# A change to a kernel

A Trainium2 kernel in Tile. Each change is traced through the code before it is run; then its result is given, and at the end why.

## The inputs

From the reference program:

~~~python
D_MODEL = 1024
BATCH = 1
SEQ = 512
DEPTH = 1
MIX_A = D_MODEL // 2
MIX_B = D_MODEL - MIX_A
CHUNK = 128
A_GROUPS = 4
A_GROUP_DIM = MIX_A // A_GROUPS
B_HEAD_DIM = 64
B_HEADS = MIX_B // B_HEAD_DIM
LORA_W = 64
LORA_A = 64
LORA_G = 160
RWKV_COLS = 3 * MIX_B + LORA_W + LORA_A + LORA_G
IN_COLS = 2 * MIX_A + RWKV_COLS
FFN_HIDDEN = ((8 * D_MODEL + 3 * 256 - 1) // (3 * 256)) * 256
ALPHA = (2 * DEPTH) ** 0.25
BETA = (8 * DEPTH) ** -0.25
LN_EPS = 1e-5
GN_EPS = 64e-5
D_MIX = D_MODEL
D_NSA = D_MIX // 2
D_CONV = D_MIX - D_NSA
HEAD_DIM = 64
N_HEADS = D_NSA // HEAD_DIM
N_KV = 2
REP = N_HEADS // N_KV
KV_W = N_KV * HEAD_DIM
N_GATES = 3 * N_HEADS
D_IN = D_NSA + 6 * KV_W + N_GATES + 3 * D_CONV
L_CMP = 32
S_CMP = 16
L_SLC = 64
N_SEL = 16
WINDOW = 512
Q_BLOCK = 128
CMP_HIDDEN = 256
CONV_W = 3
D_FF = 2816
N_BUCKETS = 32
MAX_DIST = 128
RMS_EPS = 1e-6
NEG = -1e30
FORCE_BONUS = 1e4
_drawn_inputs = setup_inputs
def setup_inputs(seed=0):
    out = dict(first_inputs(seed))
    for name, value in second_inputs(seed + 1).items():
        if name != "x":
            out[name + "_2"] = value
    return out
def setup_inputs(seed=0):
    import zlib
    import numpy as np
    out = dict(_drawn_inputs(seed))
    spreads = {}
    factors = {'b_ada': 2.867,
     'sg_ln_g': 8.0,
     'sg_ln_b': 38.459,
     'b_s': 4.264,
     'w_up': 7.739,
     'a0': 8.0,
     'k_k': 36.487,
     'k_a': 8.0,
     'lnx_g': 8.0,
     'lnx_b': 40.588,
     'pe_cmp_k_2': 3.769}
    for name, (base, spread) in spreads.items():
        noise = np.random.default_rng([zlib.crc32(name.encode()), seed]).standard_normal(out[name].shape)
        drawn = base * np.exp(spread * noise) if base else spread * noise
        out[name] = jnp.asarray(drawn.astype(out[name].dtype))
    for name, factor in factors.items():
        out[name] = (out[name] * factor).astype(out[name].dtype)
    return out
~~~

## The kernel

This version passes the check below. Parts that the changes do not touch are left out, as marked.

~~~python
import bisect
import heapq
import math
from contextlib import ExitStack, contextmanager
import numpy as np
import concourse.bass as bass
import concourse.tile as tile
from concourse import mybir
F32 = mybir.dt.float32
F32R = mybir.dt.float32r
I32 = mybir.dt.int32
AF = mybir.ActivationFunctionType
ALU = mybir.AluOpType
AX = mybir.AxisListType
PSUM = bass.MemoryType.PSUM
DRAM = bass.MemoryType.DRAM
S = 512
# ... lines 18 to 20 left out
LN_EPS = 1e-5
GN_EPS = 64e-5
RMS_EPS = 1e-6
NEG = -1e30
NFF = 22
HALVES = (slice(0, 256), slice(256, 512))
# ... lines 27 to 32 left out
VOFF = {}
_o = 0
for _n, _l in _VECS:
# ... lines 36 to 42 stand in the diff
    COFF[_n] = _o
    _o += _l
NCON = _o
def _units(w, splits):
    k, n = w.shape
    npad = -n % 128
    if npad:
        w = np.concatenate([w, np.zeros((k, npad), w.dtype)], 1)
    return np.ascontiguousarray(w.reshape(k // 128, 128, -1, 128).transpose(2, 1, 0, 3).reshape(-1, 128, k))
def _consts():
    f = np.float32
    i = np.arange(128)
    same = (i[:, None] // 64 == i[None] // 64).astype(f)
    c = {
        "ident": np.eye(128, dtype=f),
        "blk": same,
        "blkc": (np.eye(128) - same / 64).astype(f),
        "ones": np.full((128, 128), 1.0 / D, f),
        "tril": (i[:, None] <= i[None]).astype(f),
    }
# ... lines 63 to 68 stand in the diff
    y = np.arange(640)
    d = 511 - y
    dm = np.maximum(d, 1).astype(f)
    large = 16 + (np.log(dm / f(16)) / f(math.log(128 / 16)) * f(16)).astype(np.int32)
    b = np.where(d < 16, d, np.minimum(large, 31))
    hot = np.zeros((33, 640), f)
# ... lines 75 to 77 left out
    return np.ascontiguousarray(con), np.ascontiguousarray(scan), hot
def pack(inp):
    g = {k: np.asarray(v) for k, v in inp.items()}
    f = np.float32
    def col(v):
        v = v.reshape(-1)
        if v.size % 128:
            v = np.concatenate([v, np.zeros(-v.size % 128, v.dtype)])
# ... lines 86 to 90 left out
    yperm = np.concatenate([np.r_[64 * h:64 * h + 64, 64 * h + 128:64 * h + 192] for h in (0, 1, 4, 5)])
# ... lines 92 to 98 left out
    for n, l in _VECS:
# ... lines 100 to 105 left out
        assert cols[-1].shape == (128, l), (n, cols[-1].shape)
    a["vec"] = np.ascontiguousarray(np.concatenate(cols, 1))
# ... lines 108 to 137 left out
class Recorder:
# ... lines 139 to 160 left out
    def at(self, prio, ahead=15000.0):
        old, self.prio, self.ahead = (self.prio, self.ahead), prio, ahead
        yield
        self.prio, self.ahead = old
    @staticmethod
    def box(ap):
# ... lines 167 to 171 left out
        ps, pn = d[0]
# ... lines 173 to 175 left out
    def copy(self, out, in_):
        self.either(("vector", "tensor_copy", (out, in_), {}), ("scalar", "copy", (out, in_), {}))
    def either(self, *alts):
        self.add(*alts[0])
        op = self.ops[-1]
        for e, m, a, k in alts[1:]:
            op["alts"].append((e, m, a, k, self.cost(e, m, op)))
# ... lines 183 to 195 left out
        for aps, write in ((ins, False), (outs, True)):
# ... lines 197 to 203 left out
        for aps, write in ((ins, False), (outs, True)):
# ... lines 205 to 223 left out
    def cost(e, m, op):
# ... lines 225 to 242 left out
        ps = any(x.space == PSUM for x in op["ins"])
# ... lines 244 to 250 left out
        if m == "bn_stats":
            f = op["ins"][0].shape[-1]
        if m in ("tensor_scalar", "tensor_copy", "memset") and not ps and o.space != PSUM:
            return 60 + 0.53 * f + 60 * ptr
        return 65 + 1.05 * f + 60 * ptr
    def schedule(self):
        ops = self.ops
        N = len(ops)
        succ = [[] for _ in ops]
# ... lines 260 to 264 left out
        first, last = {}, {}
        for op in ops:
            for t in op["names"]:
                if t in self.tile_tag:
                    first.setdefault(t, op["n"])
                    last[t] = op["n"]
        tags = {k: [] for k in self.slots}
        for t in sorted(first, key=lambda t: (first[t], t)):
            tags[self.tile_tag[t]].append(t)
        pos, live = {}, {}
        for k, lst in tags.items():
            ends = []
            L = []
            for i, t in enumerate(lst):
                pos[t] = i
                ends = [e for e in ends if e >= first[t]] + [last[t]]
# ... lines 281 to 287 left out
        lacks = [0] * N
        uses = {}
        for op in ops:
# ... lines 291 to 296 stand in the diff
        behind = [0.0] * N
        start = [None] * N
        state = {"table": 0, "dma": 0.0, "ring": 0.0}
# ... lines 300 to 319 left out
        def regrant(k, now):
            again = True
            while again and pending[k] and free[k] > 0:
                again = False
                for item in sorted(pending[k]):
                    _, _, t, n = item
                    if t in granted:
                        pending[k].remove(item)
                        got(n, now)
                        again = True
                        break
                    if may(k, t):
                        pending[k].remove(item)
                        give(k, t)
                        got(n, now)
# ... lines 335 to 341 left out
                front[k] += 1
        def got(n, now):
            lacks[n] -= 1
# ... lines 345 to 350 stand in the diff
                push(max(now, ready_at[n]), "ready", n)
                return
            for t in need:
                pending[self.tile_tag[t]].append((ops[n]["pr"], n, t, n))
            for k in {self.tile_tag[t] for t in need}:
                push(max(now, ready_at[n]), "rel", (k, None))
# ... lines 357 to 361 left out
        while heap:
            t = heap[0][0]
            touched = set()
# ... lines 365 to 370 stand in the diff
                elif kind == "free":
                    idle[x] = True
                    touched.add(x)
                else:
                    k, tn = x
                    if tn is not None:
# ... lines 377 to 379 left out
            for e in self.ENGINES:
                if e not in touched or not idle[e]:
                    continue
                while avail[e] and start[avail[e][0][1]] is not None:
# ... lines 384 to 387 left out
                if e == "scalar":
                    best = None
                    for c in avail[e]:
                        if c[0] == pr and start[c[1]] is None:
                            s = self.table(ops[c[1]])
                            key = (0 if s in (0, state["table"]) else 1, c[1])
                            if best is None or key < best:
# ... lines 395 to 426 left out
                for y in succ[x]:
# ... lines 428 to 436 left out
                    ready_at[y] = max(ready_at[y], r)
# ... lines 438 to 445 left out
        if len(seqs) != N:
            stuck = [n for n in range(N) if start[n] is None]
# ... lines 448 to 450 left out
    def table(self, op):
        e, m, a, k, _ = op["alts"][0]
# ... lines 453 to 455 left out
    def issue(self, tc):
        seqs = self.schedule()
        with tc.manual_schedule():
            for x in seqs:
                op = self.ops[x]
                e, m, a, k, _ = op["call"]
                op["i"] = getattr(getattr(self.nc, e), m)(*a, **k)
class Net:
    NT = 72
    NW = 9
    def __init__(self, ctx, tc, a, o, tap=None):
        self.a, self.o = a, o
        self.nc = Recorder(tc.nc)
        self._tap = tap or (lambda *k: None)
        pool = lambda n, **k: ctx.enter_context(tc.tile_pool(name=n, bufs=1, **k))
# ... lines 471 to 476 stand in the diff
    def mm(self):
        self.n += 1
        return self.nc.tile(self.ps, [128, S], F32, "mm", f"mm{self.n}", 2)
    def aux(self, tag, shape=None):
        self.n += 1
        return self.nc.tile(self.ps, shape or [128, S], F32, tag, f"{tag}{self.n}", 1)
    def sm(self, shape, tag, bufs=2):
        self.n += 1
        return self.nc.tile(self.sp, shape, F32, tag, f"{tag}{self.n}", bufs)
    def const(self, shape, name):
        return self.cp.tile(shape, F32, name=name)
    def dram(self, shape, name):
        return self.dp.tile(shape, F32, name=name)
# ... lines 490 to 494 left out
    def C(self, name):
        return self.con[:, COFF[name]:COFF[name] + dict(_CONS)[name]]
    def tt(self, out, a, b, op):
        self.nc.either(("vector", "tensor_tensor", (out, a, b, op), {}), ("gpsimd", "tensor_tensor", (out, a, b, op), {}))
# ... lines 499 to 506 stand in the diff
        self.n += 1
        raw, h, l = (nc.tile(self.wp, [128, 8, 128], t, "w", f"w{self.n}{x}", self.NW) for x, t in zip("rhl", (F32, F32R, F32R)))
        with nc.at(-1):
            o = 0
            for ap in aps:
                n = ap.shape[1] // 128
                nc.sync.dma_start(raw[:, o:o + n], ap.rearrange("p (k c) -> p k c", k=n))
                o += n
            nc.scalar.copy(h[:, :o], raw[:, :o])
            self.tt(l[:, :o], raw[:, :o], h[:, :o].bitcast(F32), ALU.subtract)
        return h, l
    def passes(self, p, u, o, xs, ts, first, last):
        nc = self.nc
        h, l = u
        n = len(xs)
        for i, (w, s) in enumerate(((h, 0), (h, 1), (l, 0))):
            for k in range(n):
                nc.tensor.matmul(p, w[:, o + k], xs[k][s][:, ts], start=(first and i == 0 and k == 0),
# ... lines 525 to 527 left out
    def gemm(self, w, j, xs, k0=0, units=None, ts=slice(0, S)):
        p = self.mm()[:, 0:ts.stop - ts.start]
        nk = len(xs)
        for u, b in units or self.units(w, j, nk, k0):
            self.passes(p, u, 0, xs[b:b + 8], ts, b == 0, b + 8 >= nk)
        return p
    def gemm_halves(self, w, js, xs, epi):
        us = [self.units(w, j, len(xs)) for j in js]
        for ts in HALVES:
            for j, u in zip(js, us):
                epi(j, self.gemm(w, j, xs, units=u, ts=ts), ts)
    def gemm_tail(self, w, js, xs, epi):
# ... lines 540 to 547 stand in the diff
                    self.passes(ps[j][i], u, 0, xs[b:e], ts, b == 0, False)
        for j in js:
            us[j] = self.wload(w[j][:, 128 * cuts[2]:])
        for i, ts in enumerate(HALVES):
            for j in js:
                self.passes(ps[j][i], us[j], 0, xs[cuts[2]:], ts, False, True)
                epi(j, ps[j][i], ts)
# ... lines 555 to 561 left out
    def ada(self, c0, c1, prio=None):
        nc = self.nc
        w_ada = self.a["wada"]
        p = self.aux("tr")
        for k in range(8):
            w = [self.T(), self.T()]
            for t, c in zip(w, (c0, c1)):
                with nc.at(nc.prio if prio is None else prio, 2000.0):
# ... lines 570 to 575 left out
        p2 = self.aux("tr")
        for j in range(2):
            nc.tensor.transpose(p2[:, 128 * j:128 * j + 128], m[:, 128 * j:128 * j + 128], self.C("ident"))
        for b, c in enumerate((c0, c1)):
# ... lines 580 to 583 left out
    def start(self):
        nc, a = self.nc, self.a
        xt = [[self.T() for _ in range(2)] for _ in range(4)]
# ... lines 587 to 596 left out
        with nc.at(0):
            for t in range(4):
                st = self.sm([128, 2, 6], "st")
                for h in range(2):
                    nc.vector.bn_stats(st[:, h], xt[t][h])
                nc.vector.bn_aggr(mvs[:, t], st)
            nc.vector.tensor_scalar(rs[:, 0], mvs[:, :, 1], LN_EPS, None, ALU.add)
            self.rsqrt(rs[:, 0])
            nc.vector.scalar_tensor_tensor(rs[:, 1], mvs[:, :, 0], -1.0, rs[:, 0], ALU.mult, ALU.mult)
            for h in range(2):
                for t in range(4):
                    x, m, o = xt[t][h], rs[:, 0, t:t + 1], rs[:, 1, t:t + 1]
                    nc.either(("vector", "tensor_scalar", (x, x, m, o, ALU.mult, ALU.add), {}),
                              ("scalar", "activation", (x, x, AF.Identity), {"scale": m, "bias": o}))
        egb = self.const([128, 16], "egb")
        nc.vector.tensor_scalar(egb, self.V("emb_ln_g", 0, 16), ALPHA, None, ALU.mult)
        x0 = []
        for j in range(8):
            p = self.aux(("pz", "pg")[j % 2])
            for t in range(4):
                nc.tensor.transpose(p[:, 128 * t:128 * t + 128], xt[t][j // 4][:, 128 * (j % 4):128 * (j % 4) + 128], self.C("ident"))
            x = self.T()
            nc.scalar.activation(x, p, AF.Identity, scale=egb[:, j:j + 1], bias=egb[:, 8 + j:9 + j])
            self.tap("x0", j, x)
            x0.append(x)
        self.xd = self.dram([8, 128, S], "xd")
        sc1 = self.const([128, 8], "sc1")
        hs = []
        tiles = (20, 12, 8, 16)
        ps = [self.mm(), self.mm(), self.aux("py"), self.aux("pu")]
        for half in range(2):
            with nc.at(0):
                self.ada(512 * half, D + 512 * half, -2 + half)
            b = 4 * half
            with nc.at(-2):
                nc.vector.tensor_scalar(sc1[:, b:b + 4], self.mod[:, 8 + b:12 + b], 1.0, 1 / ALPHA, ALU.add, ALU.mult)
            with nc.at(-2):
                for j in range(b, b + 4):
                    h = self.T()
                    nc.vector.tensor_scalar(h, x0[j], sc1[:, j:j + 1], self.mod[:, j:j + 1], ALU.mult, ALU.add)
                    hs.append(self.split(h))
# ... lines 638 to 645 stand in the diff
        t = self.T()
        nc.scalar.activation(t, p, AF.Copy, scale=self.omu[:, j:j + 1])
        nc.vector.scalar_tensor_tensor(t[:, 1:], p[:, :511], self.V("mu", j), t[:, 1:], ALU.mult, ALU.add)
        return t
    def shifted(self, j, hs, sep=False):
# ... lines 651 to 654 left out
        self.nc.scalar.activation(t, p, AF.Copy, scale=self.omu[:, j:j + 1])
        self.nc.scalar.activation(u, p, AF.Copy, scale=self.V("mu", j))
        self.tt(t[:, 1:], t[:, 1:], u[:, :511], ALU.add)
        return t
    def mixing1(self, hs, ps):
# ... lines 660 to 668 left out
        ident, blk = self.C("ident"), self.C("blk")
        wc = self.const([128, 4, 16], "wc")
        H = lambda e: slice(64 * e, 64 * e + 64)
        c3 = lambda t: t.rearrange("p (c t) -> p c t", t=32)
        r8 = lambda t: t.rearrange("p (c u) -> p c u", u=64)
        wdad = self.shift(ps[0], 12)
# ... lines 675 to 677 left out
        for p in range(4):
            for src, lo, vn, out in ((th, 0, "w0", sw), (wdad, 64, "a0", sa)):
                z = self.aux(("aux", "pz", "tr")[len(sw + sa) % 3])
                nc.tensor.matmul(z, lora[lo:lo + 64, 128 * p:128 * p + 128], src[lo:lo + 64], start=True, stop=True)
                t = self.T()
                nc.scalar.activation(t, z, AF.Sigmoid, bias=self.V(vn, p))
# ... lines 684 to 688 left out
        now = lambda p, sep=False: [lambda t=t: self.shifted(t + p, hs, sep) for t in (4, 0, 8)]
# ... lines 690 to 702 left out
        with nc.at(0):
            R = self.solve(1, ntd[1])
            Y += self.chain(1, pairs, R, wc)
        with nc.at(2):
# ... lines 707 to 712 left out
            res = []
            for j in range(8):
                q = self.gemm(a["wout"], j, ya)
                r = self.T()
                nc.sync.dma_start(r, self.xd[j])
                nc.vector.scalar_tensor_tensor(r, q, self.mod[:, 16 + j:17 + j], r, ALU.mult, ALU.add)
                res.append(r)
        yb = []
        with nc.at(1):
            for p in range(4):
                yc = self.aux("pz")
                nc.tensor.matmul(yc, self.C("blkc"), Y[p], start=True, stop=True)
                sq = self.T()
                nc.scalar.activation(sq, yc, AF.Square)
                rs = self.norms(sq, "pu", 1.0 / 64, GN_EPS)
# ... lines 728 to 731 left out
                for src, op in ((bv, ALU.add), (gate, ALU.mult)):
                    t = self.T()
                    nc.sync.dma_start(t, src[p])
                    self.tt(y, y, t, op)
                self.tap("yb", p, y)
                yb.append(self.split(y))
        return ya, yb, res
    def rsqrt(self, v):
        nc = self.nc
# ... lines 741 to 753 stand in the diff
        p = self.aux(tag, [128, 8])
        for s in range(4):
            nc.tensor.matmul(p[:, 2 * s:2 * s + 2], sq[:, 128 * s:128 * s + 128], self.C("half"), start=True, stop=True)
        v = self.sm([128, 8], "nrm", 3)
        if scale is None:
            nc.vector.tensor_scalar(v, p, eps, None, ALU.max)
        else:
            nc.vector.tensor_scalar(v, p, scale, eps, ALU.mult, ALU.add)
        self.rsqrt(v)
        w = self.T()
        nc.copy(w.rearrange("p (n d) -> p n d", d=64), v[:, :, None].to_broadcast([128, 8, 64]))
        b = self.aux(tag)
        for s in range(4):
            c = slice(128 * s, 128 * s + 128)
            nc.tensor.matmul(b[:, c], w[:, c], self.C("ident"), start=True, stop=True)
# ... lines 769 to 774 stand in the diff
        p = 2 * q + b
        H = lambda e: slice(64 * e, 64 * e + 64)
# ... lines 777 to 780 left out
        W = self.sm([128, 16, 33], "w1", 2)
        Wi = self.T()
        nc.gpsimd.memset(W[:, :, 0:1], 1.0)
        nc.scalar.activation(W[:, :, 1:33], c3(cs), AF.Exp, scale=-KAPPA)
        nc.scalar.activation(Wi, cs, AF.Exp, scale=KAPPA)
# ... lines 786 to 788 left out
        sq = self.T()
        nc.scalar.activation(sq, k, AF.Square, scale=self.V("k_k", p))
        rn = self.norms(sq, "aux", None, 1e-24)
# ... lines 792 to 795 left out
        self.tt(kb, kk, sa[p], ALU.mult)
        k2 = self.T()
        nc.vector.tensor_scalar(k2, sa[p], self.V("k_a", p), oka[:, p:p + 1], ALU.mult, ALU.add)
        self.tt(k2, k2, k, ALU.mult)
        self.tap("k2", p, k2)
        P, B = [], []
        for h in range(2):
            cc = slice(8 * h, 8 * h + 8)
# ... lines 804 to 806 left out
            self.tt(B[h][:, :, b], c3(kb)[:, cc], c3(Wi)[:, cc], ALU.mult)
            self.tt(B[h][:, :, 1 - b], c3(k2)[:, cc], c3(Wi)[:, cc], ALU.mult)
        r = rf()
        self.tap("r", p, r)
        for h in range(2):
            cc = slice(8 * h, 8 * h + 8)
            self.tt(P[h][:, :, 1], c3(r)[:, cc], W[:, cc, 1:33], ALU.mult)
        half = self.C("half")
        AR, BD, G, bt = [], [], [], []
        for i in range(4):
# ... lines 817 to 825 left out
            pg = self.aux("pg")
# ... lines 827 to 829 left out
            nc.vector.tensor_tensor(gt, pg.rearrange("p (c x) -> p c x", c=4), self.C("gmask")[:, None, :].to_broadcast([128, 4, 128]), ALU.mult)
# ... lines 831 to 858 left out
        nc.tensor.matmul(sb, self.C("blk"), bq, start=True, stop=True)
# ... lines 860 to 895 left out
    def chain(self, q, pairs, R, wc):
# ... lines 897 to 899 left out
        for c in range(16):
            i, ci, h, ch = c // 4, c % 4, c // 8, c % 8
            pz = self.aux("pz", [128, 64])
# ... lines 903 to 913 left out
            pu = self.aux("pu", [128, 64])
# ... lines 915 to 931 left out
            if ch == 0:
                py = self.aux("py", [128, 2, 8, 32])
# ... lines 934 to 962 left out
    def gmlp_v(self, hs):
        nc, a = self.nc, self.a
        ident = self.C("ident")
# ... lines 966 to 977 left out
        for n in range(4):
# ... lines 979 to 981 left out
            st, mv, rs = self.sm([128, 6], "st"), self.sm([128, 2], "mv"), self.sm([128, 1], "rs")
# ... lines 983 to 1002 left out
    def gmlp(self, vnd, ud):
# ... lines 1004 to 1007 left out
        nc.gpsimd.tensor_tensor(ws4, ws4, self.C("tril")[:, None, :].to_broadcast([128, 4, 128]), ALU.mult)
        bs = self.T()
        nc.sync.dma_start(bs, a["rows"][0:1].to_broadcast([128, 512]))
# ... lines 1011 to 1016 left out
        for j in range(4):
            u = self.T()
            nc.sync.dma_start(u, ud[j])
            s = self.aux("tr")
# ... lines 1021 to 1023 left out
            nc.vector.tensor_tensor(t.rearrange("p (n t) -> p n t", n=4), s.rearrange("p (n t) -> p n t", n=4),
                                    bs[:, None, 128 * j:128 * j + 128].to_broadcast([128, 4, 128]), ALU.add)
            self.tt(t, t, u, ALU.mult)
# ... lines 1027 to 1029 left out
    def vec_prep(self):
# ... lines 1031 to 1035 left out
        nc.gpsimd.tensor_tensor(v[:, 1], v[:, 1], self.mod[:, 24:32], ALU.add)
        nc.gpsimd.tensor_scalar(v[:, 2], self.V("ln1_g", 0, 8), ALPHA, None, ALU.mult)
        nc.gpsimd.tensor_scalar(v[:, 3], self.V("ln1_b", 0, 8), ALPHA, None, ALU.mult)
# ... lines 1039 to 1127 stand in the diff
                self.passes(p, us[j // 2], 4 * (j % 2), yb, ts, True, True)
                self.ln_add(res, j, p, self.mod[:, 16 + j:17 + j], ts)
            self.ln_done(res, ts, each)
        wfi = a["wfi"]
        fs, act = [], {}
        def epi(m, p, ts):
# ... lines 1134 to 1139 left out
            if len(fs) == j:
                fs.append((self.T(F32R), self.T(F32R)))
            t = act[j][:, ts]
            nc.vector.tensor_tensor(t, t, p, ALU.mult)
            self.split(t, fs[j], ts)
# ... lines 1145 to 1150 stand in the diff
        return fs
    def block1_out(self, fs):
        nc, a = self.nc, self.a
        w = a["wfo"]
        res = []
        for j in range(8):
# ... lines 1157 to 1176 stand in the diff
        def epi(j, p, ts):
            self.ln_add(res, j, p, self.mod[:, 40 + j:41 + j], ts)
# ... lines 1179 to 1199 stand in the diff
        nc.sync.dma_start(tab, a["tab"])
        hot = [self.T(), self.T()]
        nc.sync.dma_start(hot[0][0:33], a["hot"][:, 0:512])
        nc.sync.dma_start(hot[1][0:33, 0:128], a["hot"][:, 512:640])
        row = [self.T(), self.T()]
        self.td = self.dram([8, 128, 640], "td")
        for b, (c0, n) in enumerate(((0, 512), (512, 128))):
            p = self.aux("pu")
            nc.tensor.matmul(p[0:8, :n], tab, hot[b][0:33, :n], start=True, stop=True)
            nc.vector.tensor_copy(row[b][0:8, :n], p[0:8, :n])
            nc.sync.dma_start(self.td[:, :, c0:c0 + n], row[b][0:8, None, :n].to_broadcast([8, 128, n]))
    def mixing2(self, hs):
        nc, a = self.nc, self.a
        ident = self.C("ident")
        win = a["win2"]
# ... lines 1215 to 1221 stand in the diff
        def keys(t):
            K = [self.T(F32R), self.T(F32R)]
            l = self.T(F32R)
            for g in range(2):
                nc.scalar.copy(K[g][H(g)], t[H(g)])
# ... lines 1227 to 1229 left out
        KS = {6: keys(raw[6])}
        for j in (8,):
            p = self.gemm(win, j, hs)
            t = self.T()
            nc.vector.tensor_tensor(t, p, Rm, ALU.mult)
            KS[j] = keys(t)
        SA, qf = [], []
        for j in range(4):
            p = self.gemm(win, j, hs)
            t = self.T()
            nc.vector.scalar_tensor_tensor(t, p, 0.125, Rm, ALU.mult, ALU.mult)
            A = [self.T(F32R), self.T(F32R)]
            l = self.T(F32R)
            for g in range(2):
                nc.scalar.copy(A[g][H(g)], t[H(g)])
# ... lines 1245 to 1249 left out
        for j in (7, 9):
            p = self.gemm(win, j, hs)
            t = self.T()
            nc.vector.tensor_tensor(t, p, Rm, ALU.mult)
            pt = self.aux("tr")
            for s in range(4):
                nc.tensor.transpose(pt[:, 128 * s:128 * s + 128], t[:, 128 * s:128 * s + 128], ident)
            vt = self.T()
            nc.copy(vt, pt)
# ... lines 1259 to 1270 left out
        for h in range(8):
            t = self.T()
            src = self.td[h]
# ... lines 1274 to 1304 left out
    def attend(self, i, SA, qf, KS, V, kcT, vcS, gt4, TT, os):
        nc = self.nc
        ident = self.C("ident")
        N = 128 * (i + 1)
        nv = 8 * i + 7
        ts = slice(128 * i, 128 * i + 128)
        H = lambda g: slice(64 * g, 64 * g + 64)
        po = self.aux("py")
        for g in range(2):
            pc = self.aux("aux")
# ... lines 1315 to 1328 left out
                nc.vector.tensor_scalar(ls, ls, self.C("rowm"), None, ALU.mult)
# ... lines 1330 to 1365 left out
    def compress(self, kcv):
        nc, a = self.nc, self.a
        ident = self.C("ident")
# ... lines 1369 to 1371 left out
        for i, (src, pn, wn) in enumerate(((kcv[0], "pek", "wk1"), (kcv[1], "pev", "wv1"))):
            kst = [self.T(), self.T()]
            for g in range(2):
                for par in range(2):
                    nc.sync.dma_start(kst[g][64 * par:64 * par + 64, 0:511], src[64 * g:64 * g + 64, par:511 + par])
            for hb in range(2):
                blk = self.T()
                b4 = blk.rearrange("p (l u) -> p l u", l=8)
                nc.gpsimd.memset(b4[:, :, 62:64], 0.0)
                for g in range(2):
                    kv = kst[g][:, 16 * hb:16 * hb + 496].rearrange("p (n l q) -> p l n q", l=8, q=2)[:, :, :, 0]
                    pe = self.V(pn, 8 * hb, 8)[:, :, None].to_broadcast([128, 8, 31])
                    self.tt(b4[:, :, 31 * g:31 * g + 31], kv, pe, ALU.add)
# ... lines 1385 to 1394 left out
        pt = self.aux("tr")
        for k in range(2):
            nc.tensor.transpose(pt[:, 128 * k:128 * k + 128], hs[:, 128 * k:128 * k + 128], ident)
# ... lines 1398 to 1400 left out
        kcT = self.sm([128, 32], "kcT", 1)
        vcS = self.sm([32, 2, 64], "vcS", 1)
        pk = self.aux("pg")
# ... lines 1404 to 1407 left out
        pv = self.aux("aux")
# ... lines 1409 to 1411 left out
        nc.vector.tensor_copy(vcS[0:31], pv[0:31, 0:128].rearrange("p (g d) -> p g d", g=2))
        return kcT, vcS
    def block2_ffn(self, os, y):
# ... lines 1415 to 1421 stand in the diff
            t = self.T()
            nc.sync.dma_start(t, self.x2d[j])
            x.append(t)
        Rf = self.T()
        for ts in HALVES:
            for j in range(8):
                p = self.mm()[:, :256]
# ... lines 1429 to 1436 stand in the diff
                self.tt(xj, xj, e, ALU.add)
                h, l = hs[j]
# ... lines 1439 to 1455 stand in the diff
            nc.scalar.activation(t, z, AF.Copy, scale=self.V("fconv", 88 + m))
            nc.vector.scalar_tensor_tensor(t[:, 1:], z[:, :511], self.V("fconv", 44 + m), t[:, 1:], ALU.mult, ALU.add)
            nc.vector.scalar_tensor_tensor(t[:, 2:], z[:, :510], self.V("fconv", m), t[:, 2:], ALU.mult, ALU.add)
# ... lines 1459 to 1461 left out
            else:
                self.tt(t, t, act[m - NFF], ALU.mult)
                self.tap("f2", m - NFF, t)
                fs.append(self.split(t))
        order = [m for j in range(NFF) for m in (j, NFF + j)]
        self.gemm_halves(wup, order[:3], hs, epi)
        for m in order[3:]:
            epi(m, self.gemm(wup, m, hs), slice(0, S))
        return fs
    def block2_out(self, fs):
# ... lines 1472 to 1474 left out
        for j in range(8):
            t = self.T()
# ... lines 1477 to 1497 stand in the diff
        ya, yb, res = net.mixing1(hs, ps)
        fs = net.block1_ffn(ya, yb, res)
        net.t5()
        hs = net.block1_out(fs)
        os, y = net.mixing2(hs)
        fs = net.block2_ffn(os, y)
        net.block2_out(fs)
# ... lines 1505 to 1513 left out
def kernel(**inputs):
# ... lines 1515 to 1518 left out
    a = {k: nc.dram_tensor(k, v.shape, mybir.dt.from_np(v.dtype), kind="ExternalInput").ap() for k, v in arrays.items()}
    o = {"out": nc.dram_tensor("out", (D, S), F32, kind="ExternalOutput").ap()}
# ... lines 1521 to 1523 left out
    return np.ascontiguousarray(r.results[0]["out"].T)[None]
~~~

## The check

Each version is built for the chip and then run in the instruction-level simulator with its race detector on. The run must end, and the outputs must be finite and agree with the reference within bounds. A version can fail by a data race, a semaphore race, a deadlock, NaN or inf, wrong values, a read of memory that it has not written, or a refusal by the build. The simulator fills memory that was never written with NaN and refuses most reads of bytes that still belong to an earlier tile. Tile gives a tile its slot at its first write; tiles of one tag take their slots in the order in which the code first writes them, while other ready work may be reordered; a deadlock over slots is found when the kernel is built.

## Change 1, to the kernel above

~~~diff
--- before.py
+++ after.py
@@ -36,7 +36,7 @@
     VOFF[_n] = _o
     _o += _l
 NV = _o
-_CONS = [("ident", 128), ("blk", 128), ("blkc", 128), ("ones", 128), ("tril", 128), ("gmask", 128), ("rowm", 1), ("half", 2)]
+_CONS = [("ident", 128), ("blk", 128), ("blkc", 128), ("ones", 128), ("tril", 128), ("gmask", 128), ("rowm", 1), ("half", 2), ("sel", 1)]
 COFF = {}
 _o = 0
 for _n, _l in _CONS:
@@ -63,6 +63,7 @@
     k, t = i[:, None], i[None]
     c["gmask"] = ((k // 32 % 2 == t // 32 % 2) & (k % 32 < t % 32 + t // 64)).astype(f)
     c["half"] = (i[:, None] // 64 == np.arange(2)).astype(f)
+    c["sel"] = (i % 32 == 0).astype(f)[:, None]
     c["rowm"] = (i >= 31).astype(f)[:, None]
     con = np.concatenate([c[n] for n, _ in _CONS], 1)
     scan = np.broadcast_to((np.arange(S) % 32 != 0).astype(f), (128, S))
@@ -291,6 +292,7 @@
             for t in op["names"]:
                 uses[t] = uses.get(t, 0) + 1
         heap, seq = [], 0
+        self.td, self.tr = {}, {}
         avail = {e: [] for e in self.ENGINES}
         idle = {e: True for e in avail}
         ready_at = [0.0] * N
@@ -345,6 +347,7 @@
             if lacks[n] == 0:
                 push(max(now, ready_at[n]), "ready", n)
         def deps_done(n, now):
+            self.td[n] = max(now, ready_at[n])
             need = [t for t in ops[n]["names"] if t in self.tile_tag and t not in granted]
             lacks[n] = len(need)
             if not need:
@@ -365,6 +368,7 @@
             while heap and heap[0][0] <= t + 1e-9:
                 _, _, kind, x = heapq.heappop(heap)
                 if kind == "ready":
+                    self.tr[x] = t
                     for alt in ops[x]["alts"]:
                         heapq.heappush(avail[alt[0]], (ops[x]["pr"], x))
                         touched.add(alt[0])
@@ -471,6 +475,7 @@
         self.cp, self.tp, self.wp, self.sp = pool("const"), pool("slab"), pool("w"), pool("small")
         self.ps, self.dp = pool("psum", space=PSUM), pool("scratch", space=DRAM)
         self.n = 0
+        self.st = {}
     def T(self, dt=F32):
         self.n += 1
         return self.nc.tile(self.tp, [128, S], dt, "t", f"t{self.n}", self.NT)
@@ -499,8 +504,8 @@
     def split(self, src, hl=None, ts=slice(0, S)):
         nc = self.nc
         h, l = hl or (self.T(F32R), self.T(F32R))
-        nc.scalar.copy(h[:, ts], src)
-        nc.vector.tensor_sub(l[:, ts], src, h[:, ts].bitcast(F32))
+        nc.copy(h[:, ts], src)
+        self.tt(l[:, ts], src, h[:, ts].bitcast(F32), ALU.subtract)
         return h, l
     def wload(self, *aps):
         nc = self.nc
@@ -540,8 +545,8 @@
         nk = len(xs)
         cuts = [0, 8, nk - 8, nk]
         ps, us = {}, {}
-        for j, tag in zip(js, ("aux", "pg")):
-            ps[j] = (self.mm()[:, 0:256], self.aux(tag)[:, 0:256])
+        for j, a, b in zip(js, ("aux", "pg", "tr"), (None, None, "pu")):
+            ps[j] = (self.aux(a)[:, 0:256], (self.aux(b) if b else self.mm())[:, 0:256])
             for b, e in zip(cuts[:2], cuts[1:]):
                 u = self.wload(w[j][:, 128 * b:128 * e])
                 for i, ts in enumerate(HALVES):
@@ -638,8 +643,8 @@
             for t, p in zip(tiles, ps):
                 u = self.wload(a["win"][t][:, 128 * b:128 * b + 512])
                 self.passes(p, u, 0, hs[b:b + 4], slice(0, S), half == 0, half == 1)
-        for j in range(8):
-            nc.sync.dma_start(self.xd[j], x0[j])
+        with nc.at(2):
+            self.center(x0, [self.T() for _ in range(8)], "aux")
         return hs, ps
     def shift(self, p, j):
         nc = self.nc
@@ -741,13 +746,18 @@
         n = 1
         for x in v.shape[1:]:
             n *= x
-        w = self.sm([128, 2, 8], "nw", 3)
+        w = self.sm([128, 3, 8], "nw", 3)
         y, t = w[:, 0, :n], w[:, 1, :n]
         nc.vector.tensor_scalar(y.bitcast(I32), v.bitcast(I32), -0.5, 1597463007.0, ALU.mult, ALU.add)
-        for i in range(3):
-            nc.vector.tensor_tensor(t, y, y, ALU.mult)
-            nc.vector.scalar_tensor_tensor(t, t, -0.5, v, ALU.mult, ALU.mult)
-            nc.vector.scalar_tensor_tensor(v if i == 2 else y, t, 1.5, y, ALU.add, ALU.mult)
+        nc.vector.tensor_tensor(t, y, y, ALU.mult)
+        nc.vector.tensor_tensor(t, t, v, ALU.mult)
+        u = w[:, 2, :n]
+        nc.vector.tensor_scalar(u, t, 0.37509650, -1.25137508, ALU.mult, ALU.add)
+        nc.vector.tensor_tensor(t, t, u, ALU.mult)
+        nc.vector.scalar_tensor_tensor(y, t, 1.87627971, y, ALU.add, ALU.mult)
+        nc.vector.tensor_tensor(t, y, y, ALU.mult)
+        nc.vector.scalar_tensor_tensor(t, t, -0.5, v, ALU.mult, ALU.mult)
+        nc.vector.scalar_tensor_tensor(v, t, 1.5, y, ALU.add, ALU.mult)
         return v
     def norms(self, sq, tag, scale, eps):
         nc = self.nc
@@ -769,6 +779,9 @@
         return b
     def scaled(self, out, x, m):
         self.nc.either(("scalar", "mul", (out, x, m), {}), ("vector", "tensor_scalar", (out, x, m, None, ALU.mult), {}))
+    def affine(self, out, x, m, b):
+        self.nc.either(("scalar", "activation", (out, x, AF.Identity), {"scale": m, "bias": b}),
+                       ("vector", "tensor_scalar", (out, x, m, b, ALU.mult, ALU.add), {}))
     def pair(self, q, b, krv, ntd, scan, sw, sa, oka, wc, bv):
         nc = self.nc
         ident = self.C("ident")
@@ -1039,89 +1052,99 @@
         nc.gpsimd.tensor_tensor(v[:, 4], self.V("g_mpre", 0, 8), self.V("ln2_g", 0, 8), ALU.mult)
         nc.gpsimd.tensor_tensor(v[:, 5], self.V("g_mpre", 0, 8), self.V("ln2_b", 0, 8), ALU.mult)
         self.vp = lambda i, j: v[:, i, j:j + 1]
-    def rows(self, ts, s2, s1, eps):
+    def sums(self, st, xs, n):
+        nq = st.shape[0] // 32
+        for j, x in xs:
+            q = j % nq
+            self.nc.tensor.matmul(st[32 * q:32 * q + 32], self.C("ones")[:, 0:32], x, start=j < nq, stop=j >= n - nq)
+    def stats(self, tag, j, n, x, ts, every):
+        if j == 0 and ts.start == 0:
+            self.st[tag] = [(p, []) for t in (self.aux(tag),) for p in (t[0:64, 0:256], t[64:128, 0:256])]
+        for i, h in enumerate(HALVES):
+            if ts.start <= h.start and h.stop <= ts.stop:
+                p, xs = self.st[tag][i]
+                xs.append((j, x[:, h.start - ts.start:h.stop - ts.start]))
+                if j % every == every - 1:
+                    self.sums(p, xs, n)
+                    xs.clear()
+        return self.st[tag][ts.start // 256][0]
+    def center(self, x, out, tag):
+        nc = self.nc
+        p = self.aux(tag)
+        self.sums(p, list(enumerate(x)), 8)
+        m = self.T()
+        nc.copy(m, p)
+        p = self.aux(tag)
+        nc.tensor.matmul(p, self.C("sel").to_broadcast([128, 128]), m, start=True, stop=True)
+        m = self.T()
+        nc.copy(m, p)
+        for j in range(8):
+            self.tt(out[j], x[j], m, ALU.subtract)
+            nc.sync.dma_start(self.xd[j], out[j])
+    def rows(self, ts, st, mean, eps, tag="pz"):
         nc = self.nc
         n = (ts.stop - ts.start) // 128
-        one = self.C("ones")[:, 0:1]
-        p = self.aux("tr", [128, 2, 4])
+        g = 64 * (ts.start // 256)
+        sc = self.T()[g:g + 64, :128 * n]
+        nc.copy(sc, st)
+        p = self.aux(tag, [128, 2, 4])
         for t in range(n):
-            c = slice(ts.start + 128 * t, ts.start + 128 * t + 128)
-            for i, s in enumerate((s2, s1)):
-                if s is not None:
-                    nc.tensor.matmul(p[:, i, t:t + 1], s[:, c], one, start=True, stop=True)
+            for i in range(1 + mean):
+                k = slice(0, 64) if not mean else slice(32 - 32 * i, 64 - 32 * i)
+                k = slice(g + k.start, g + k.stop)
+                nc.tensor.matmul(p[:, i, t:t + 1], sc[k.start - g:k.stop - g, 128 * t:128 * t + 128], self.C("sel")[k], start=True, stop=True)
         v = self.sm([128, 3, 4], "rows", 2)
         var = v[:, 0, :n]
-        if s1 is not None:
+        if mean:
             nc.vector.tensor_copy(v[:, 1, :n], p[:, 1, :n])
             nc.vector.scalar_tensor_tensor(v[:, 2, :n], v[:, 1, :n], -1.0, v[:, 1, :n], ALU.mult, ALU.mult)
-            nc.vector.tensor_tensor(var, p[:, 0, :n], v[:, 2, :n], ALU.add)
-            nc.vector.tensor_scalar(var, var, eps, None, ALU.add)
+            nc.vector.scalar_tensor_tensor(var, p[:, 0, :n], eps, v[:, 2, :n], ALU.add, ALU.add)
         else:
             nc.vector.tensor_scalar(var, p[:, 0, :n], eps, None, ALU.add)
         self.rsqrt(var)
-        out = []
-        for i, tag in enumerate(("pz", "pu")[:1 if s1 is None else 2]):
+        b = self.aux(tag)
+        for i in range(1 + mean):
             if i:
                 nc.vector.tensor_tensor(v[:, 1, :n], v[:, 1, :n], var, ALU.mult)
-            b = self.aux(tag)
             for t in range(n):
-                nc.tensor.matmul(b[:, 128 * t:128 * t + 128], v[:, i, t:t + 1].to_broadcast([128, 128]), self.C("ident"), start=True, stop=True)
-            out.append(b[:, :128 * n])
-        return out if s1 is not None else out[0]
-    def ln_new(self):
-        self.ln = {"S": self.T(), "c": self.T(), "S2": self.T()}
+                o = 256 * i + 128 * t
+                nc.tensor.matmul(b[:, o:o + 128], v[:, i, t:t + 1].to_broadcast([128, 128]), self.C("ident"), start=True, stop=True)
+        return b if mean else b[:, :128 * n]
     def ln_add(self, res, j, p, gate, ts):
         nc = self.nc
-        s, c, s2 = self.ln["S"][:, ts], self.ln["c"][:, ts], self.ln["S2"][:, ts]
         e = res[j][:, ts]
         nc.vector.scalar_tensor_tensor(e, p, gate, e, ALU.mult, ALU.add)
-        if j == 0:
-            return
-        if j < 4:
-            nc.vector.tensor_tensor(s, s if j > 1 else res[0][:, ts], e, ALU.add)
-        if j < 3:
-            return
-        sq = lambda: self.T()[:, ts]
-        if j == 3:
-            n = ts.stop - ts.start
-            pm = self.aux("pz")[:, :n]
-            nc.tensor.matmul(pm, self.C("ones"), s, start=True, stop=True)
-            nc.scalar.mul(c, pm, 2.0)
-            for i in (4, 0, 1, 2, 3, 5, 6, 7):
-                self.tt(res[i][:, ts], res[i][:, ts], c, ALU.subtract)
-            nc.vector.scalar_tensor_tensor(s, c, -4.0, s, ALU.mult, ALU.add)
-            for i in range(4):
-                q = sq() if i else s2
-                nc.scalar.activation(q, res[i][:, ts], AF.Square)
-                if i:
-                    self.tt(s2, s2, q, ALU.add)
-            return
-        q = sq()
+        q = self.T()[:, :ts.stop - ts.start]
         nc.scalar.activation(q, e, AF.Square)
-        nc.vector.tensor_tensor(s, s, e, ALU.add)
-        nc.vector.tensor_tensor(s2, s2, q, ALU.add)
+        self.stats("py", 2 * j, 16, e, ts, 4)
+        self.ln = self.stats("py", 2 * j + 1, 16, q, ts, 4)
     def ln_done(self, res, ts, each):
         nc = self.nc
-        rb, db = self.rows(ts, self.ln["S2"], self.ln["S"], LN_EPS)
+        t = self.T()
+        rb, db = t[:, 0:256], t[:, 256:512]
+        b = self.rows(ts, self.ln, True, LN_EPS)
+        for i, o in enumerate((rb, db)):
+            nc.copy(o, b[:, 256 * i:256 * i + 256])
         for j in range(8):
             e = res[j][:, ts]
-            nc.vector.tensor_tensor(e, e, rb, ALU.mult)
-            nc.vector.tensor_tensor(e, e, db, ALU.subtract)
+            self.tt(e, e, rb, ALU.mult)
+            self.tt(e, e, db, ALU.subtract)
             each(j, e, ts)
+    def sum_sq(self, x, j, ts, tag):
+        q = self.T()[:, :ts.stop - ts.start]
+        self.nc.scalar.activation(q, x, AF.Square)
+        return self.stats(tag, j, 8, q, ts, 4)
     def block1_ffn(self, ya, yb, res):
         nc, a = self.nc, self.a
         w = a["wout"]
         us = [self.wload(w[2 * i][:, 512:1024], w[2 * i + 1][:, 512:1024]) for i in range(4)]
-        self.ln_new()
         hs = [(self.T(F32R), self.T(F32R)) for _ in range(8)]
         xa = [self.T() for _ in range(8)]
         def each(j, e, ts):
             h = self.T()[:, ts]
-            nc.scalar.activation(h, e, AF.Identity, scale=self.vp(0, j), bias=self.vp(1, j))
+            self.affine(h, e, self.vp(0, j), self.vp(1, j))
             self.split(h, hs[j], ts)
             nc.gpsimd.tensor_scalar(xa[j][:, ts], e, self.vp(2, j), self.vp(3, j), ALU.mult, ALU.add)
-            if ts.stop == S:
-                nc.sync.dma_start(self.xd[j], xa[j])
         for ts in HALVES:
             for j in range(8):
                 p = self.mm()[:, :256]
@@ -1145,6 +1168,8 @@
         order = [m for j in range(NFF) for m in (j, NFF + j)]
         self.gemm_halves(wfi, order[:3], hs, epi)
         for m in order[3:]:
+            if m == order[4]:
+                self.center(xa, xa, "aux")
             epi(m, self.gemm(wfi, m, hs), slice(0, S))
         for j in range(NFF):
             self.tap("f", j, act[j])
@@ -1157,20 +1182,18 @@
             r = self.T()
             nc.sync.dma_start(r, self.xd[j])
             res.append(r)
-        self.ln_new()
         hs = [(self.T(F32R), self.T(F32R)) for _ in range(8)]
         x2 = [self.T() for _ in range(8)]
-        s2 = self.T()
         self.Rm, self.Rm2 = self.T(), self.T()
         self.x2d = self.dram([8, 128, S], "x2d")
         def each(j, e, ts):
             x = x2[j][:, ts]
             h = self.T()[:, ts]
-            nc.scalar.activation(h, e, AF.Identity, scale=self.vp(4, j), bias=self.vp(5, j))
+            self.affine(h, e, self.vp(4, j), self.vp(5, j))
             self.split(h, hs[j], ts)
-            with nc.at(2):
+            with nc.at(1):
                 nc.gpsimd.tensor_scalar(x, e, self.V("ln2_g", j), self.V("ln2_b", j), ALU.mult, ALU.add)
-                self.sum_sq(s2[:, ts], x, j == 0, ts)
+                self.s2 = self.sum_sq(x, j, ts, "aux")
                 if ts.stop == S:
                     self.tap("x2", j, x2[j])
                     nc.sync.dma_start(self.x2d[j], x2[j])
@@ -1179,21 +1202,13 @@
             if j < 7:
                 return
             self.ln_done(res, ts, each)
-            r = self.rows(ts, s2, None, RMS_EPS)
+            r = self.rows(ts, self.s2, False, RMS_EPS, "pg")
             nc.scalar.copy(self.Rm[:, ts], r)
             nc.scalar.activation(self.Rm2[:, ts], r, AF.Square)
-        for j in range(6):
+        for j in range(5):
             epi(j, self.gemm(w, j, fs), slice(0, S))
-        self.gemm_tail(w, [6, 7], fs, epi)
+        self.gemm_tail(w, [5, 6, 7], fs, epi)
         return hs
-    def sum_sq(self, s2, x, first, ts):
-        nc = self.nc
-        if first:
-            nc.scalar.activation(s2, x, AF.Square)
-        else:
-            q = self.T()[:, ts]
-            nc.scalar.activation(q, x, AF.Square)
-            self.tt(s2, s2, q, ALU.add)
     def t5(self):
         nc, a = self.nc, self.a
         tab = self.sm([33, 8], "tab", 1)
@@ -1215,7 +1230,8 @@
         Rm = self.Rm
         raw = {j: self.T() for j in (4, 5, 6)}
         def epi(j, p, ts):
-            nc.vector.tensor_tensor(raw[j][:, ts], p, Rm[:, ts], ALU.mult)
+            nc.copy(raw[j][:, ts], p)
+            self.tt(raw[j][:, ts], raw[j][:, ts], Rm[:, ts], ALU.mult)
         self.gemm_halves(win, [4, 5, 6], hs, epi)
         kcT, vcS = self.compress([raw[4], raw[5]])
         H = lambda g: slice(64 * g, 64 * g + 64)
@@ -1415,7 +1431,6 @@
         nc, a = self.nc, self.a
         w = a["wout2"]
         us = [self.wload(w[2 * i][:, 0:512], w[2 * i + 1][:, 0:512]) for i in range(4)]
-        s2, s3 = self.T(), self.T()
         hs = [(self.T(F32R), self.T(F32R)) for _ in range(8)]
         x = []
         for j in range(8):
@@ -1429,8 +1444,8 @@
                 self.passes(p, us[j // 2], 4 * (j % 2), os, ts, True, True)
                 e = y[j][:, ts]
                 nc.vector.tensor_tensor(e, e, p, ALU.add)
-                self.sum_sq(s2[:, ts], e, j == 0, ts)
-            r = self.rows(ts, s2, None, RMS_EPS)
+                st = self.sum_sq(e, j, ts, "py")
+            r = self.rows(ts, st, False, RMS_EPS)
             for j in range(8):
                 e, xj = y[j][:, ts], x[j][:, ts]
                 nc.vector.scalar_tensor_tensor(e, e, self.V("g_mpost", j), r, ALU.mult, ALU.mult)
@@ -1439,17 +1454,21 @@
                 nc.scalar.activation(h[:, ts], xj, AF.Copy, scale=self.V("g_fpre", j))
                 nc.vector.scalar_tensor_tensor(l[:, ts], xj, self.V("g_fpre", j), h[:, ts].bitcast(F32), ALU.mult, ALU.subtract)
                 with nc.at(2):
-                    self.sum_sq(s3[:, ts], xj, j == 0, ts)
+                    st = self.sum_sq(xj, j, ts, "tr")
                     if ts.stop == S:
                         self.tap("x3", j, x[j])
                         nc.sync.dma_start(self.x2d[j], x[j])
-            nc.scalar.copy(Rf[:, ts], self.rows(ts, s3, None, RMS_EPS))
+            nc.scalar.copy(Rf[:, ts], self.rows(ts, st, False, RMS_EPS))
         wup = a["wup2"]
         fs, act, pc = [], {}, {}
         def epi(m, p, ts):
             if m not in pc:
                 pc[m] = self.T()
-            nc.vector.tensor_tensor(pc[m][:, ts], p, Rf[:, ts], ALU.mult)
+            if ts.stop - ts.start < S:
+                nc.copy(pc[m][:, ts], p)
+                self.tt(pc[m][:, ts], pc[m][:, ts], Rf[:, ts], ALU.mult)
+            else:
+                nc.vector.tensor_tensor(pc[m], p, Rf, ALU.mult)
             if ts.stop < S:
                 return
             t, z = self.T(), pc[m]
@@ -1477,21 +1496,20 @@
             nc.sync.dma_start(t, self.x2d[j])
             x.append(t)
             yg.append(self.T())
-        s2 = self.T()
         def epi(j, p, ts):
             nc.scalar.activation(yg[j][:, ts], p, AF.Copy, scale=self.V("g_fpost", j))
-            self.sum_sq(s2[:, ts], p, j == 0, ts)
+            st = self.sum_sq(p, j, ts, "py")
             if j < 7:
                 return
-            r = self.rows(ts, s2, None, RMS_EPS)
+            r = self.rows(ts, st, False, RMS_EPS)
             for i in range(8):
                 e = yg[i][:, ts]
                 nc.vector.tensor_tensor(e, e, r, ALU.mult)
                 self.tt(e, e, x[i][:, ts], ALU.add)
                 nc.sync.dma_start(self.o["out"][128 * i:128 * i + 128, ts], e)
-        for j in range(6):
+        for j in range(5):
             epi(j, self.gemm(w, j, fs), slice(0, S))
-        self.gemm_tail(w, [6, 7], fs, epi)
+        self.gemm_tail(w, [5, 6, 7], fs, epi)
 def trace(net):
     with net.nc.at(1):
         hs, ps = net.start()
~~~

### Trace

1. Hunks in order.
- `_CONS` and `_consts`: adds a [128,1] column `sel`, which is 1 at rows 0, 32, 64, 96.
- Scheduler: `self.td`, `self.tr` on the Recorder, bookkeeping only. `Net.st` is a dict.
- `split`: engine choice for the copy and the subtraction.
- `gemm_tail`: three columns, with tags aux+mm, pg+mm, tr+pu.
- `start`: `center` replaces the plain stores to `xd`.
- `rsqrt`: one higher-order step plus one Newton step; tile `nw` grows to [128,3,8].
- `affine`, `sums`, `stats`, `center`, `rows`: row statistics accumulated in PSUM, tags py, aux, tr, pz, pg.
- `ln_add`, `ln_done`, `sum_sq` and the callers in blocks 1 and 2: moved to those helpers. Some PSUM evacuations become copy plus `tt`.

2. Is `sel` packed consistently? `con` is concatenated from `_CONS`, and `COFF` is formed from the same list, so `C("sel")` names a column that is written. `(i % 32 == 0)...[:, None]` is [128,1]. The Recorder's `td` is another object's attribute than `Net.td`, so the scratch tensor of `t5` is not overwritten.

3. `rsqrt`: with t = v·y², the lines give y·(1.87628 + t·(0.37510·t − 1.25138)), close to (15 − 10t + 3t²)/8, followed by y·(1.5 − 0.5·v·y²). `u = w[:, 2, :n]` lies inside the grown tile and is written before it is read. The values hold.

4. `split` offers `tt` with gpsimd as an alternative. Could an operand be in PSUM? Printed callers pass `h`, `t`, `y`, all SBUF slab tiles. `wload` already writes an F32R tile through `tt`. No illegal operand is seen.

5. `sums` by hand for LayerNorm: `st` has 64 partitions, so nq = 2 and n = 16. j=0 (e0) goes to the first quadrant with start, j=1 (q0) to the second with start; j=2, 3 add; j=14, 15 stop. The Trainium skill's PSUM page says that `first_mm` clears bits over the bank times the quadrants written. The four streams (two halves, two quadrants each) lie in four separate quadrants of one bank, so no start clears another stream. The outputs start at 0, 32, 64, 96 with M = 32 and K = 128; these are column tiles, which may share a bank.

6. Does deferral lose a contribution? `every=4`: after j=1, call 3 flushes 0..3. For full-width calls both halves receive slices `h.start - ts.start`. Column 4 leaves 8 and 9 pending in each half; in the tail, column 5 brings 10 and 11 per half and flushes; column 7 brings 15 and flushes. Nothing is left over. `sum_sq` uses n=8: j=3 and j=7 flush, with starts at 0 and 1 and stops at 6 and 7.

7. `center`: 128 partitions, so nq = 4; starts j=0..3, stops j=4..7. Rows of each quadrant hold a partial mean; `sel` broadcast sums rows 0, 32, 64, 96 into a full mean on every partition. Subtracting it from the residual shifts the next LayerNorm's input by a constant per token, which LayerNorm removes. `h` is computed from the uncentred x0. At `order[4]` both halves of `xa` are written. Values hold.

8. Could `gemm_tail` deadlock over PSUM? mm has two slots; aux, pg, tr, pu, pz, py have one each: eight banks. In `block1_out`, `each` for half 0 wants a new aux tile; `ps[5][0]` is aux and its last reader is `epi(5, half 0)`, earlier. `rows(...,"pg")` wants pg; `ps[6][0]` is read by `epi(6, half 0)`, earlier. Half 1 is in mm, mm, pu, which neither path asks for. `py` stays with the statistics while `rows` takes pz twice, the second after the first's readers. In `block2_ffn` py and tr hold statistics and pz serves `rows`. No cycle. The inner loop's reuse of `b` is harmless because the outer tuple is unpacked afresh. The slab total for 72 slots cannot be formed from the printed lines.

9. `rows` values: `sc` is a slab tile at [g:g+64], copied from all 64 written partitions. With mean, i=0 takes `slice(32, 64)` (squares), i=1 takes `slice(0, 32)` (sums). Variance is E x² + eps − mean²; `db` is mean·rstd. The arithmetic is right, and `b` keeps the two at columns 0 and 256.

10. `rows` order on the PE. For g=0, t=0, i=0: K=32 at partitions 32..63, into `p[:, 0, 0:1]`, 128 output partitions. Next i=1: K=32 at partitions 0..31, into `p[:, 1, 0:1]`. Then t=1 repeats 32, 0. For g=64 the pairs are 96 and 64. So adjacent matmuls sit in different row tiles and write the same pz bank, in all four quadrants. Does anything separate them? Both are in one loop, on one engine, into one tile `p`; the code puts no wait between them, and both need the same `sc`.

11. Does engine order suffice? The Trainium skill's PSUM page says that different row tiles cannot access one PSUM bank at the same time, that software must synchronise them, and that such a pair collides, with silently wrong sums at 1 to 2 columns. Here N = 1. The TensorE page states that matmuls in different row groups run concurrently, about 4 ns apart. Pairs in program order are therefore not kept apart, and Tile adds only queue order between two TensorE instructions. Disjoint columns 0 and 4 do not help, since the conflict is by bank and quadrant.

12. Other places with row tiles: without mean, K=64 at g for every t, one row tile per `p`, so no pair exists there. Printed older code with two row bases (`lora[lo:lo+64]`) writes to separate `z` tiles. The first mixed pair is met in `ln_done` of `block1_ffn`, and again in `block1_out`.

13. Remaining: `self.tt` on `raw` and `pc` reads SBUF after `nc.copy`; `affine` takes per-partition SBUF scalars. Both are written first.

14. Forecast: arithmetic, slots and first writes hold. The one fault is the interleaved row tiles 32/0 and 96/64 into one bank in `rows` with mean, present on every schedule that issues them adjacently. It would be reported as a PSUM bank conflict. The doubt is whether the detector counts two TensorE row tiles.

Verdict before the run: it fails with a data race (chance of passing: 46 in 100).

### Result

The version failed with a data race.

~~~text
PsumBankConflict: PSUM bank conflict (core 0): PE WRITE(pz855_1023) and the earlier PE WRITE(pz855_1023) both use PSUM bank 0, partitions 0-31, and nothing orders them: the earlier instruction is PE instruction #1770 and engine PE is only synchronized with PE instructions through #1761. PSUM collision: two Tensor Engine matmuls from different row tiles (stationary operands at SBUF partitions 32 and 0, tiling mode 32x128) write the same PSUM bank quadrant (partitions 0-127 and 0-127) without ordering. The PE array runs different row tiles of one tiling mode concurrently; on trn2 this is NRT error 1004 (PSUM_COLLISION) at 4 or more fp32 columns per matmul and silently wrong sums at 1-2 columns.
Prior Instruction I-5632 :  PE Matmult wait:S[DVE_49]>=688 out=[dt.float32@pz855_1023_set:[[8, 128], [1, 1]]] in=[dt.float32@con_81_set+25475:[[772, 32], [1, 1]], dt.float32@t854_1022_set+16384:[[512, 32], [1, 128]]] start_tensor_calc=True stop_tensor_calc=True tile_size=(32, 128) tile_position=(32, 0) 
Current Instruction I-5633 :  PE Matmult out=[dt.float32@pz855_1023_set+4:[[8, 128], [1, 1]]] in=[dt.float32@con_81_set+771:[[772, 32], [1, 1]], dt.float32@t854_1022_set:[[512, 32], [1, 128]]] start_tensor_calc=True stop_tensor_calc=True tile_size=(32, 128) tile_position=(0, 0) 
~~~

## Trying a fix

Step 10 found it: the earlier I-5632 is `rows` with i=0 from row tile 32, the current I-5633 is i=1 from row tile 0, both into `pz855_1023`. Both quantities need one row tile; `ident` columns can select each from all 64 rows.

~~~diff
--- before.py
+++ after.py
@@ -1091,7 +1091,7 @@
         for t in range(n):
             for i in range(1 + mean):
-                k = slice(0, 64) if not mean else slice(32 - 32 * i, 64 - 32 * i)
-                k = slice(g + k.start, g + k.stop)
-                nc.tensor.matmul(p[:, i, t:t + 1], sc[k.start - g:k.stop - g, 128 * t:128 * t + 128], self.C("sel")[k], start=True, stop=True)
+                o = g + 32 - 32 * i
+                pick = self.C("ident")[g:g + 64, o:o + 1] if mean else self.C("sel")[g:g + 64]
+                nc.tensor.matmul(p[:, i, t:t + 1], sc[:, 128 * t:128 * t + 128], pick, start=True, stop=True)
         v = self.sm([128, 3, 4], "rows", 2)
         var = v[:, 0, :n]
~~~

Every matmul into one `p` now has K=64 at base g, so one row tile. Column g+32 of `ident` picks the squares and column g the sums; the other rows of `sc` are finite and meet zeros. The PSUM and slab tiles are unchanged. The remaining risk is a second conflict or a numeric fault later in the run, since the simulator stopped at the first `rows` with mean. A pass is likely. Chance of passing: 82 in 100.

The patched version passed the check.

The run confirms that one row tile per `p` removes the conflict, and that no second fault shows in the simulator; the patched version was not run on a chip. The patch cures the fault: both matmuls stay, now from the same 64 partitions, with no added wait. It gives up only the overlap of the two row tiles, which was the fault itself, and keeps the rest of the change. No other printed place needs mending.

## Why change 1 failed

The deciding rule is in the PSUM page of the Trainium skill: different row tiles may not access one bank at the same time, and software must order them. Queue order does not do this, because row tiles run concurrently. Before the change, `rows` contracted all 128 partitions of `s[:, c]` in each matmul, so no two row tiles met in `p`. A chip would be harmed: the skill gives silently wrong sums at 1 to 2 columns. No chip run is shown.

The trace in hindsight. Steps 10 and 11 decided it. The result settles the doubt in step 14: the checker does count two TensorE row tiles. Step 12's remark that the other `rows` path uses one row tile holds, since it takes `slice(0, 64)` plus g. Step 4 covers printed callers only, and step 8 leaves the slab total open. The patched version passed with `gemm_tail`, `stats` and `center` unchanged, so what the trace found of those holds in the simulator.

To carry over. When a change makes matmuls run from different row tiles of one tiling mode, as here with K=32 operands at partitions 32 and 0, check that no two of them that only queue order separates write the same PSUM bank and quadrant. Disjoint columns do not protect them either.
